# A change to a kernel

A Trainium2 kernel in raw Bass. Each change is traced through the code before it is run; then its result is given, and at the end why.

## The inputs

From the reference program:

~~~python
D_MODEL = 1024
BATCH = 1
SEQ = 256
DEPTH = 2
HEAD_DIM = 64
MLA_HEADS = D_MODEL // 2 // HEAD_DIM
MLA_NOPE = 64
MLA_ROPE = 32
MLA_QK = MLA_NOPE + MLA_ROPE
MLA_V = HEAD_DIM
Q_LORA = 3 * D_MODEL // 8
KV_LORA = D_MODEL // 4
ROPE_THETA = 10000.0
Q_BLOCK = 128
DIL_HEADS = D_MODEL // 2 // HEAD_DIM
DIL_HD = HEAD_DIM
DIL_PATTERNS = ((128, 1), (512, 4), (2048, 16))
DIL_Q_BLOCK = 64
N_BUCKETS = 32
MAX_DIST = 1024
MIX_WIDTH = MLA_HEADS * MLA_V + DIL_HEADS * DIL_HD
IN_SPLITS = (Q_LORA, KV_LORA, MLA_ROPE, DIL_HEADS * DIL_HD, DIL_HEADS * DIL_HD, DIL_HEADS * DIL_HD)
IN_WIDTH = sum(IN_SPLITS)
D_FF = 2816
CONV_W = 3
EPS = 1e-6
GRID_W = 64
CTX_LEN = 256
ATTN_W = D_MODEL // 2
N_Q_HEADS = ATTN_W // HEAD_DIM
N_KV_HEADS = max(1, N_Q_HEADS // 4)
GQA_GROUP = N_Q_HEADS // N_KV_HEADS
KV_W = N_KV_HEADS * HEAD_DIM
ROPE_AXIS_DIM = HEAD_DIM // 2
FOURIER_W = D_MODEL // 4
FOURIER_GROUPS = 4
FOURIER_GROUP_DIM = FOURIER_W // FOURIER_GROUPS
HYENA_BANDS = 16
def setup_inputs(seed=0):
    out = dict(first_inputs(seed))
    for name, value in second_inputs(seed + 1).items():
        if name != "x":
            out[name + "_2"] = value
    return out
def setup_inputs(seed=0):
    import zlib
    import numpy as np
    out = dict(_drawn_inputs(seed))
    spreads = {}
    factors = {'attn_norm': 7.655,
     'g_cq': 8.0,
     'g_ckv': 8.0,
     'g_mla_q': 8.0,
     'g_mla_k': 8.0,
     'g_dil_q': 8.0,
     'g_dil_k': 8.0,
     'conv_b': 5.238,
     'g_pre_mix_2': 3.54,
     'g_post_mix_2': 16.594,
     'g_post_ffn_2': 20.339,
     'g_q_2': 8.0,
     'g_k_2': 8.0,
     'b_hy_conv_2': 30.431,
     'hy_b1_2': 6.263,
     'hy_fr1_2': 8.0,
     'hy_b2_2': 4.174,
     'hy_fr2_2': 8.0,
     'b_ffn_conv_2': 7.129,
     'g_pre_ffn_2': 3.62}
    for name, (base, spread) in spreads.items():
        noise = np.random.default_rng([zlib.crc32(name.encode()), seed]).standard_normal(out[name].shape)
        drawn = base * np.exp(spread * noise) if base else spread * noise
        out[name] = jnp.asarray(drawn.astype(out[name].dtype))
    for name, factor in factors.items():
        out[name] = (out[name] * factor).astype(out[name].dtype)
    return out
~~~

## The kernel

This version passes the check below. Parts that the changes do not touch are left out, as marked.

~~~python
from contextlib import ExitStack
import numpy as np
import concourse.bass as bass
from concourse import mybir
F32 = mybir.dt.float32
I32 = mybir.dt.int32
FR = mybir.dt.float32r
ALU = mybir.AluOpType
ACT = mybir.ActivationFunctionType
AX_X = mybir.AxisListType.X
P = 128
SEQ, D, L = 256, 1024, 2
KD = D // P
NT = SEQ // P
HEADS, HD, MQK, ROPE = 8, 64, 96, 32
QL, KVL = 384, 256
# ... lines 17 to 33 left out
COLS = [("attn_norm", 16), ("ffn_norm", 16), ("g_cq", 6), ("g_ckv", 4), ("g_dil_q", 2), ("g_dil_k", 2),
# ... lines 35 to 38 left out
HALF = ("g_dil_q", "g_dil_k", "hy_b1_2", "hy_fr1_2", "hy_b2_2", "hy_fr2_2")
COL = {}
_at = 0
for _n, _r in COLS:
    COL[_n] = _at
    _at += _r
NCOLS = _at
NGRP = (NCOLS + P - 1) // P
def constants():
# ... lines 48 to 77 left out
    hot = np.zeros((33, 512))
    hot[buck, np.arange(512)] = 1.0
    cnt = (n <= 64) * 1 + ((n % 4 == 0) & (n <= 256)) * 1 + ((n % 16 == 0) & (n <= 1024)) * 1
    hot[32] = np.where(cnt > 0, np.log(np.maximum(cnt, 1)), -1e30)
# ... lines 82 to 89 left out
def build(nc, A, out, known):
    ctx = ExitStack()
    def sb(name, shape, dt=F32):
# ... lines 93 to 95 left out
    with ctx:
# ... lines 97 to 102 left out
        colp = sb("colp", [P, NGRP * P])
# ... lines 104 to 107 left out
        ss = sb("ss", [P, 64])
        rr = sb("rr", [P, 64])
# ... lines 110 to 115 left out
        posi = sb("posi", [P, 2], mybir.dt.int32)
        posf = sb("posf", [P, 2])
        csil = sb("csil", [P, 2, 8])
# ... lines 119 to 125 left out
        def w_at(off, *shape):
            n = int(np.prod(shape))
            v = W[:, off:off + n]
            names = "abcde"[:len(shape)]
            return v.rearrange("p (%s) -> p %s" % (" ".join(names), " ".join(names)),
                               **{c: s for c, s in zip(names[:-1], shape[:-1])}) if len(shape) > 1 else v
# ... lines 132 to 139 left out
        stage = w_at(8192, NGRP, P)
        toep = w_at(0, HEADS, TOEP)
        rcs = w_at(3072, 2, NT, 16)
# ... lines 143 to 176 left out
        V_full = sem("V_full")
        V_free = sem("V_free")
# ... lines 179 to 182 left out
        cond_silu = sem("cond_silu")
# ... lines 184 to 196 left out
        latent_norm = sem("latent_norm")
        mla_heads = sem("mla_heads")
        modulation_ready = sem("modulation_ready")
        ones_written = sem("ones_written")
# ... lines 201 to 203 left out
        rope_in = sem("rope_in")
        row_max = sem("row_max")
        rows_in = sem("rows_in")
        rows_normalised = sem("rows_normalised")
        silu_done = sem("silu_done")
        sine_arg = sem("sine_arg")
        sine_done = sem("sine_done")
        sum_of_squares = sem("sum_of_squares")
        table_in = sem("table_in")
        table_out = sem("table_out")
        table_spread = sem("table_spread")
        vector_step = sem("vector_step")
        x_in = sem("x_in")
# ... lines 217 to 236 left out
        def mark(cat, *key, by=1):
            count[cat] = count.get(cat, 0) + by
            marks[(cat,) + key] = count[cat]
            if cat in ("V_free", "S_free"):
                marks[(cat,) + key] = marks[("n", cat[0]) + key] + 1
            return by
        def at(cat, *key):
            return known.get((cat,) + key, 1)
        def bank(kind, *key):
            n = known.get(("n", kind) + key, 0)
            return (PSV if kind == "V" else PSS)[:, n % 4, :]
# ... lines 248 to 251 left out
        lat = view(S2, 3200, NT, QL + KVL)
# ... lines 253 to 260 left out
        def col(name, k, rows=P):
# ... lines 262 to 295 left out
        def add_ffn(wu, wd, ph):
            first_piece[ph, "up"] = len(pieces)
            for j in range(NJ):
                add_tiles(kt_cols(wu, j * P, P), kt_cols(wu, DFF + j * P, P))
            first_piece[ph, "down"] = len(pieces)
            for j in range(0, NJ, 2):
# ... lines 302 to 310 stand in the diff
                for h in range(2):
                    add_raw(A["w_mod_2"][l, h * D // 2:(h + 1) * D // 2, :], 512 * c, 512)
        for l in range(L):
            ph = ("b1", l)
            wi = A["w_in"][l]
            add_mod(0, MOD1[l]["start"])
# ... lines 317 to 320 left out
            add_mod(0, MOD1[l]["latent"])
            for c in range(2):
                add_raw(A["w_uq"][l], 384 * c, 384)
# ... lines 324 to 329 left out
        for l in range(L):
# ... lines 331 to 341 left out
            add_mod(1, MOD2[l]["ffn"])
            add_ffn(A["w_up_2"][l], A["w_down_2"][l], ph)
            add_mod(1, MOD2[l]["end"])
        def slot_view(i):
            kin, n, _ = chunks[i]
            return ring[:, i % SLOTS, 0:kin * n].rearrange("p (k n) -> p k n", k=kin)
        def piece_views(p):
            i, (ks, cs), _ = pieces[p]
            k, n = ks.stop - ks.start, cs.stop - cs.start
            hi, lo = (t[:, p % PIECES, 0:k * n].rearrange("p (k n) -> p k n", k=k) for t in (wH, wL))
            return slot_view(i)[:, ks, cs], hi, lo
        def same_section(p, q):
            while pieces[q][2] != pieces[p][2]:
# ... lines 355 to 363 stand in the diff
        bands = {0: view(xs[:, 2:4, :].rearrange("p a b -> p (a b)"), 0, 5, TOEP), 5: w_at(16512, 3, TOEP)}
        flip = w_at(17664, P)
        H0 = 5376
# ... lines 367 to 431 left out
        def _(pe):
# ... lines 433 to 436 left out
            def open_(kind, *key):
                n = nth[kind]
                nth[kind] += 1
                marks[("n", kind) + key] = n
                if n >= 4:
                    pe.wait_ge(FREE[kind], n - 3)
                return (PSV if kind == "V" else PSS)[:, n % 4, :]
            def mm(o, a, b, start=True, stop=True):
                return pe.matmul(o, a, b, start=start, stop=stop, skip_group_check=True)
# ... lines 446 to 568 left out
            def hyena_filter(l, part):
                ph = ("filter", l)
                hw1, hw2, hw3 = hws[l]
                if part == 0:
                    pe.wait_ge(block2_in, at("block2_in", "all"))
                    mm(open_("V", ph, "h1")[0:64, 0:SEQ], hw1, zt).then_inc(V_full, mark("V_full", ph, "h1"))
                if part == 1:
                    pe.wait_ge(sine_done, at("sine_done", ph, 1))
                    mm(open_("V", ph, "h2")[0:64, 0:SEQ], hw2, h1[0:64, :]).then_inc(V_full, mark("V_full", ph, "h2"))
                if part == 2:
                    pe.wait_ge(sine_done, at("sine_done", ph, 2))
                    for t in range(NT):
                        mm(open_("V", ph, "h3", t), h2[0:64, t * P:(t + 1) * P], hw3).then_inc(V_full, mark("V_full", ph, "h3", t))
# ... lines 582 to 592 left out
            def ffn(ph, ntok, tiles, act):
# ... lines 594 to 598 left out
                banks = [(t, h, "VS"[t % 2], open_("VS"[t % 2], ph, "down", t, h)) for t in tiles for h in range(2)]
# ... lines 600 to 604 left out
                    if j == NJ - 1:
                        ins.then_inc(FULL[kind], mark(kind + "_full", ph, "down", t, h))
            pe.wait_ge(ident_in, at("ident_in", "all"))
# ... lines 608 to 621 stand in the diff
                modulation(0, MOD1[l]["latent"])
                for kin, base, off in ((3, 0, 0), (2, 3, QL)):
                    for t in range(NT):
                        pe.wait_ge(latent_norm, at("latent_norm", ph, base, t))
                        transposes("VS"[t], (ph, "lat", base, t),
                                   [(lat[:, t, off + k * P:off + (k + 1) * P], slice(k * P, k * P + P)) for k in range(kin)])
                for base, kin, n in ((0, 3, 384), (3, 2, 512)):
                    pe.wait_ge(V_free, at("V_free", ph, "lat", base, 0))
                    pe.wait_ge(S_free, at("S_free", ph, "lat", base, 1))
                    for c in range(2):
                        if base == 0 or c == 0:
# ... lines 633 to 649 left out
                if l == 0:
                    pe.wait_ge(table_spread, at("table_spread", "all"))
                    for h in range(HEADS):
                        src = bands[0][:, h, :] if h < 5 else bands[5][:, h - 5, :]
                        mm(open_("V", "band", h)[:, 0:TOEP], flip, src).then_inc(V_full, mark("V_full", "band", h))
# ... lines 655 to 662 left out
                have_features(ph + ("ffn",), range(NT))
                ffn(ph, SEQ, range(NT), act1)
            for l in range(L):
# ... lines 666 to 669 left out
                def gate_rows(which):
                    for v in range(nt // 2):
                        pe.wait_ge(gate_diag, at("gate_diag", ph, which, v))
                        for h in range(2):
                            b = open_("V", ph, "gate", which, v, h)
# ... lines 675 to 683 stand in the diff
                for m in range(6):
                    tile_split(ntok, ph, "hy", m)
                wf = chunk()
                for s in range(nt // 2):
                    for t in range(NT):
                        pe.wait_ge(FREE["VS"[t]], at("VS"[t] + "_free", ph, "kvf", 2 * s + t))
                    for f in range(2):
                        b = open_("S", ph, "fl", s, f)
                        accum(b[:, :], [(ft[:, 2 * s + t, f * P:(f + 1) * P], foul[:, t, :]) for t in range(NT)], "S", (ph, "fl", s, f))
                    pe.wait_ge(S_free, at("S_free", ph, "fl", s, 1))
                    b = open_("S", ph, "fd", s)
# ... lines 695 to 734 left out
                modulation(1, MOD2[l]["ffn"])
                to_features(ph + ("ffn",), range(nt))
                gate_rows(1)
# ... lines 738 to 748 stand in the diff
                    if who == "pe":
                        sp.wait_ge(used, n)
                    else:
                        sp.wait_ge(piece_split, n)
                v = slot_view(i)
                for (ks, cs), src in parts:
                    sp.dma_start(v[:, ks, cs], src).then_inc(loaded[i % SLOTS], 16)
        def ffn_products(gp, ph, ntok, act):
            def product(j):
                gp.wait_ge(silu_done, at("silu_done", ph, j))
                if j == 0 and ph[0] == "b1":
# ... lines 760 to 781 left out
        def _(gp):
            def load(o, i, cat, *key):
                gp.dma_start(o, i).then_inc(SEM[cat], mark(cat, *key, by=16))
            gp.memset(ones[:, :], 1.0).then_inc(ones_written, mark("ones_written", "all"))
            gp.memset(ones33[:, :], 1.0).then_inc(ones_written, mark("ones_written", "all"))
            gp.memset(stage[:, NGRP - 1, :], 0.0).then_inc(ones_written, mark("ones_written", "all"))
            gp.wait_ge(ones_written, at("ones_written", "all"))
# ... lines 789 to 795 left out
            for l in range(L):
                if l:
                    gp.wait_ge(mla_heads, at("mla_heads", ("b1", l - 1)))
                for j, nm in enumerate(("g_mla_q", "g_mla_k")):
                    load(gq1[:, j, :], A[nm][l:l + 1, :].to_broadcast([P, MQK]), "gain1_in", l)
                if l == 0:
                    gp.wait_ge(V_free, at("V_free", "table"))
                    load(tab_dram, tabrow, "table_out", "all")
                    gp.wait_ge(table_out, at("table_out", "all"))
# ... lines 805 to 807 left out
                if l == L - 1:
                    gp.wait_ge(V_free, at("V_free", ("b1", l), "out", 1, 1))
# ... lines 810 to 815 left out
                    for t in range(NT):
                        load(xs[:, 2 + t, :], A["ctx_2"][0, t * P:(t + 1) * P, :], "block2_in", "all")
                    for f in range(L):
                        for j, nm in enumerate(("g_q_2", "g_k_2")):
                            load(gq2[:, f, j, :], A[nm][f:f + 1, :].to_broadcast([P, HD]), "block2_in", "all")
                ffn_products(gp, ("b1", l), SEQ, act1)
            for l in range(L):
                ffn_products(gp, ("b2", l), SEQ if l == L - 1 else 512, act2)
            gp.wait_ge(residual_updated, at("residual_updated", ("b2", L - 1), "ffn", 1))
            for t in range(NT):
                load(out[0, t * P:(t + 1) * P, :], xs[:, t, :], "out_stored", "all")
            gp.wait_ge(out_stored, at("out_stored", "all"))
# ... lines 828 to 834 stand in the diff
                return 1
            def told(cat, *key):
                by = mark(cat, *key)
                newest[0], newest[1] = SEM[cat], marks[(cat,) + key]
                return by
            def wrap(x, k, r):
                v.tensor_scalar(k, x, INV2PI, MAGIC, ALU.mult, ALU.add).then_inc(vector_step, step())
                v.wait_ge(vector_step, steps[0])
                v.tensor_scalar(k, k, MAGIC, None, ALU.subtract).then_inc(vector_step, step())
                v.wait_ge(vector_step, steps[0])
                src = x
                for c in (C1, C2, C3):
                    v.scalar_tensor_tensor(r, k, -c, src, ALU.mult, ALU.add).then_inc(vector_step, step())
                    v.wait_ge(vector_step, steps[0])
                    src = r
                return v.tensor_scalar(r, r, PI_IN, -PI_IN, ALU.min, ALU.max)
            def rms(dst, sums, n, scale=None):
                v.wait_ge(newest[0], newest[1])
                v.wait_ge(vector_step, steps[0])
                x, y, t = nwt[0:P, 0, 0:size(dst)], dst, nwt[0:P, 1, 0:size(dst)]
                if len(dst.shape) == 3:
                    x, t = (a.rearrange("p (t h) -> p t h", h=dst.shape[2]) for a in (x, t))
                v.tensor_scalar(x, sums, n * EPS, None, ALU.add).then_inc(vector_step, step())
                v.wait_ge(vector_step, steps[0])
                v.tensor_scalar(t.bitcast(I32), x.bitcast(I32), 1, None, ALU.logical_shift_right).then_inc(vector_step, step())
                v.wait_ge(vector_step, steps[0])
                v.tensor_scalar(y.bitcast(I32), t.bitcast(I32), -1.0, 1597463007.0, ALU.mult, ALU.add).then_inc(vector_step, step())
                v.wait_ge(vector_step, steps[0])
                for _ in range(3):
                    v.tensor_tensor(t, y, y, ALU.mult).then_inc(vector_step, step())
                    v.wait_ge(vector_step, steps[0])
                    v.scalar_tensor_tensor(t, t, -0.5, x, ALU.mult, ALU.mult).then_inc(vector_step, step())
                    v.wait_ge(vector_step, steps[0])
                    v.scalar_tensor_tensor(y, t, 1.5, y, ALU.add, ALU.mult).then_inc(vector_step, step())
                    v.wait_ge(vector_step, steps[0])
                if scale is not None:
                    v.tensor_scalar(dst, dst, scale, None, ALU.mult).then_inc(vector_step, step())
                    v.wait_ge(vector_step, steps[0])
# ... lines 873 to 881 left out
            def split_out(dst, src, cat, *key):
                k, c = dst
                v.tensor_copy(hH[:, k, c], src).then_inc(vector_step, step())
                v.wait_ge(vector_step, steps[0])
                return v.tensor_tensor(hL[:, k, c], src, hH[:, k, c].bitcast(F32), ALU.subtract).then_inc(SEM[cat], told(cat, *key))
            def to_features(ph, tiles, gain, shift=None, mod=(0, ()), before=None):
                tiles = list(tiles)
                for i in range(len(tiles) + 2):
                    if i < len(tiles):
                        t = tiles[i]
                        if before:
                            before(t)
# ... lines 894 to 899 stand in the diff
                        t = tiles[i - 1]
                        if i >= 3:
                            v.wait_ge(feat_split, at("feat_split", ph, tiles[i - 3]))
                        v.wait_ge(V_full, at("V_full", ph, "hT", t))
                        b = bank("V", ph, "hT", t)
                        for k in range(4):
                            o, src = raw_h[:, t % 2, k, :], b[:, k * P:(k + 1) * P]
                            if shift:
                                ins = v.tensor_scalar(o, src, gain(k, t), shift(k, t), ALU.mult, ALU.add)
                            else:
                                ins = v.tensor_scalar(o, src, gain(k, t), None, ALU.mult)
# ... lines 911 to 916 left out
            def add_down(ph):
                def add(t):
                    if t >= NT:
                        return
                    for h in range(2):
# ... lines 922 to 924 left out
                        v.tensor_tensor(x, x, b[:, :], ALU.add).then_inc(FREE["VS"[t]], told("VS"[t] + "_free", ph, "down", t, h))
                return add
            def attention(ph, units):
                n = len(units)
                for i in range(n + 4):
                    if i < n:
                        u = units[i]
                        g = u["nseg"]
                        if u["bias"] is not None:
# ... lines 934 to 939 left out
                            src = sc(i)
                        else:
                            v.wait_ge(S_full, at("S_full", ph, "score", i))
                            src = bank("S", ph, "score", i)
# ... lines 944 to 978 left out
                        v.tensor_copy(mrow[:, :], bank("V", "modrow", l, cs[i])[0:2, :]).then_inc(V_free, told("V_free", "modrow", l, cs[i]))
# ... lines 980 to 982 left out
                    v.tensor_tensor(modc[:, l, :, 4 * c:4 * c + 4], bank("V", "modcol", l, c)[:, 0:8].rearrange("p (m v) -> p v m", v=2),
                                    colp[:, m:m + 4].unsqueeze(1).to_broadcast([P, 2, 4]), ALU.add).then_inc(V_free, told("V_free", "modcol", l, c))
            def hyena_filter(l, part):
                ph = ("filter", l)
                if part < 2:
# ... lines 988 to 990 left out
                    v.tensor_scalar(ha[0:64, :], bank("V", ph, h)[0:64, 0:SEQ], col(bn, l, 64), col(fn, l, 64),
                                    ALU.add, ALU.mult).then_inc(V_free, told("V_free", ph, h))
                    v.wait_ge(V_free, at("V_free", ph, h))
                    wrap(ha[0:64, :], hk[0:64, :], ha[0:64, :]).then_inc(sine_arg, told("sine_arg", ph, part + 1))
                if part == 2:
                    v.wait_ge(block2_in, at("block2_in", "all"))
                    for t in range(NT):
                        v.wait_ge(V_full, at("V_full", ph, "h3", t))
                        v.tensor_tensor(hfil[:, t, :], bank("V", ph, "h3", t), decay[:, t, :], ALU.mult).then_inc(V_free, told("V_free", ph, "h3", t))
                    v.wait_ge(V_free, at("V_free", ph, "h3", 1))
                    v.tensor_tensor(hsum[:, :, :], hfil[:, :, 0:HYW], hfil[:, :, HYW:512], ALU.add).then_inc(vector_step, step())
                    v.tensor_tensor(hdif[:, :, :], hfil[:, :, 0:HYW], hfil[:, :, HYW:512], ALU.subtract).then_inc(vector_step, step())
# ... lines 1003 to 1013 left out
                        v.tensor_copy(KFL[l][:, f_, :, :], bank("V", ph, "KF", f_).rearrange("p (r c) -> p r c", r=2)).then_inc(V_free, told("V_free", ph, "KF", f_))
            def ffn_taps(ph, ntok, wname, l):
                for j in range(NJ):
# ... lines 1017 to 1019 left out
                    for g in range(2):
# ... lines 1021 to 1025 left out
                        taps(b[g], cbuf(2 * j + g)[:, 0:ntok], ntok, col(wname, l * 132 + u), None, True).then_inc(vector_step, step())
# ... lines 1027 to 1030 left out
                        taps(b[g], cbuf(2 * j + g)[:, 0:ntok], ntok, None, col(wname, l * 132 + 88 + u), False).then_inc(V_free, told("V_free", ph, "up", j, g))
            def rotate(x1, x2, c, s, tmp):
                v.tensor_tensor(tmp[0], x1, c, ALU.mult)
                v.tensor_tensor(tmp[1], x2, s, ALU.mult)
                v.tensor_tensor(tmp[2], x2, c, ALU.mult)
                v.tensor_tensor(tmp[3], x1, s, ALU.mult).then_inc(vector_step, step())
# ... lines 1037 to 1067 stand in the diff
                v.tensor_copy(lat[:, 0, 0:QL], b[:, 0:QL]).then_inc(V_free, told("V_free", ph, "in", 0, 0))
                splits_to(first_piece[ph, "in", 1] + 3)
                v.wait_ge(V_full, at("V_full", ph, "in", 1, 0))
                b = bank("V", ph, "in", 1, 0)
                v.tensor_copy(lat[:, 0, QL:QL + KVL], b[:, 0:KVL])
                v.tensor_copy(qk[:, 0, 8:16, 64:96], b[:, KVL:KVL + ROPE].unsqueeze(1).to_broadcast([P, 8, ROPE])).then_inc(V_free, told("V_free", ph, "in", 1, 0))
                for c in range(3):
                    splits_to(first_piece[ph, "in", 2 + c] + 3)
                    v.wait_ge(V_full, at("V_full", ph, "in", 2 + c, 0))
                    b = bank("V", ph, "in", 2 + c, 0)
# ... lines 1078 to 1089 stand in the diff
                    b = bank("V", ph, "lat", base, 0)
                    for k in range(kin):
                        ins = v.tensor_scalar(latT[:, base + k, 0:P], b[:, k * P:(k + 1) * P], col(nm, l * kin + k), None, ALU.mult)
                    ins.then_inc(V_free, told("V_free", ph, "lat", base, 0))
# ... lines 1094 to 1096 left out
                    v.tensor_copy(qk[:, 0, 4 * c:4 * c + 4, :], b[:, 0:384].rearrange("p (h d) -> p h d", h=4)).then_inc(V_free, told("V_free", ph, "lift", 0, c, 0))
# ... lines 1098 to 1101 left out
                    v.tensor_copy(vh[:, 0, 4 * c:4 * c + 4, :], bh[:, :, 64:128]).then_inc(V_free, told("V_free", ph, "lift", 3, c, 0))
                v.wait_ge(head_squares, at("head_squares", ph, "dil"))
                v.tensor_reduce(hr[:, 0:32].rearrange("p (k h) -> p k h", k=8), sqd.rearrange("p k (h d) -> p k h d", h=4),
                                    AX_X, ALU.add).then_inc(vector_step, step())
# ... lines 1106 to 1108 left out
                v.tensor_scalar(hk_, hk_, float(np.sqrt(HD)), None, ALU.mult).then_inc(vector_step, step())
# ... lines 1110 to 1114 left out
                v.wait_ge(newest[0], newest[1])
                v.wait_ge(vector_step, steps[0])
                v.tensor_reduce(hr[:, 0:32], sq_heads.rearrange("p (h d) -> p h d", h=32), AX_X, ALU.add).then_inc(vector_step, step())
                v.wait_ge(vector_step, steps[0])
                rms(hr[:, 0:32], hr[:, 0:32], MQK)
                v.tensor_scalar(hk_, hk_, float(np.sqrt(MQK)), None, ALU.mult).then_inc(vector_step, step())
                v.wait_ge(vector_step, steps[0])
                v.tensor_tensor(x, x, hr[:, 0:32].unsqueeze(2).to_broadcast([P, 32, MQK]), ALU.mult).then_inc(vector_step, step())
                v.wait_ge(vector_step, steps[0])
                v.wait_ge(gain1_in, at("gain1_in", l))
                for j in range(2):
                    x = qk[:, :, 8 * j:8 * j + 8, :]
                    v.tensor_tensor(x, x, gq1[:, j, :].unsqueeze(1).unsqueeze(1).to_broadcast([P, NT, 8, MQK]), ALU.mult).then_inc(vector_step, step())
                v.wait_ge(vector_step, steps[0])
                v.wait_ge(sine_done, at("sine_done", "rope"))
# ... lines 1130 to 1148 left out
                        v.tensor_copy(toep[:, h, :], bank("V", "band", h)[:, 0:TOEP]).then_inc(V_free, told("V_free", "band", h))
                attention(ph, units1)
                for c in range(2):
                    splits_to(first_piece[ph, "out", c] + 3, 0 if c else 2)
                    for t in range(NT if c == 0 else 0):
# ... lines 1154 to 1156 left out
                        v.tensor_tensor(x, x, b[:, :], ALU.add).then_inc(V_free, told("V_free", ph, "out", c, t))
                def add_out(t):
                    v.wait_ge(V_full, at("V_full", ph, "out", 1, t))
                    x = xs[:, t, 512:D]
                    v.tensor_tensor(x, x, bank("V", ph, "out", 1, t), ALU.add).then_inc(V_free, told("V_free", ph, "out", 1, t))
# ... lines 1162 to 1165 left out
            for l in range(L):
# ... lines 1167 to 1170 left out
                if l == 0:
                    v.wait_ge(block2_in, at("block2_in", "all"))
# ... lines 1173 to 1175 left out
                for w, (pre, post) in enumerate((("g_pre_mix_2", "g_post_mix_2"), ("g_pre_ffn_2", "g_post_ffn_2"))):
                    gcols = [colp[:, COL[n] + 8 * l:COL[n] + 8 * l + 8].unsqueeze(1).to_broadcast([P, 2, 8]) for n in (pre, post)]
                    v.scalar_tensor_tensor(modg[:, w, :, :], modc[:, l, :, 24 * w + 8:24 * w + 16], 1.0, gcols[0], ALU.add, ALU.mult).then_inc(vector_step, step())
                    v.tensor_tensor(gac[:, w, :, :], modc[:, l, :, 24 * w + 16:24 * w + 24], gcols[1], ALU.mult).then_inc(vector_step, step())
                v.wait_ge(vector_step, steps[0])
                v.tensor_copy(posf[:, 0:1], modg[:, 0, 0, 0:1]).then_inc(modulation_ready, told("modulation_ready", ph))
                v.wait_ge(vector_step, steps[0])
                def gate_rows(w):
                    for s in range(nt // 2):
                        if s:
                            v.wait_ge(V_full, at("V_full", ph, "gate", w, s - 1, 1))
                        for k in range(KD):
                            ins = v.tensor_scalar(diag[:, k, :], ident[:, :], gac[:, w, s, k:k + 1], None, ALU.mult)
                        ins.then_inc(gate_diag, told("gate_diag", ph, w, s))
                        for h in range(2):
                            v.wait_ge(V_full, at("V_full", ph, "gate", w, s, h))
                            b = bank("V", ph, "gate", w, s, h)
                            v.tensor_copy(gg[:, s, h * 512:(h + 1) * 512], b[:, :]).then_inc(V_free, told("V_free", ph, "gate", w, s, h))
                def post(stage_, tiles):
                    for t in tiles:
                        v.wait_ge(sum_of_squares, at("sum_of_squares", ph, "post", stage_, t))
                        rms(rr[:, 4 + t:5 + t], ss[:, 4 + t:5 + t], D, SQD)
# ... lines 1198 to 1206 stand in the diff
                    b = bank("V", ph, "q", t)
                    v.tensor_copy(bqk[:, t, 0:8, :].rearrange("p (j g) d -> p g j d", g=2),
                                       b[:, :].rearrange("p (g j d) -> p g j d", g=2, d=HD)).then_inc(V_free, told("V_free", ph, "q", t))
# ... lines 1210 to 1218 left out
                for m in range(6):
# ... lines 1220 to 1224 left out
                    taps(b, c, ntok, col("w_hy_conv_2", 18 * l + m), None, True).then_inc(vector_step, step())
# ... lines 1226 to 1233 left out
                for t0, t1, h0, h1_ in parts:
                    n, nh = t1 - t0, h1_ - h0
                    h_ = hr[:, 0:40].rearrange("p (t h) -> p t h", t=4)[:, t0:t1, h0:h1_]
                    v.tensor_reduce(h_, sqb[:, t0:t1, h0:h1_, :], AX_X, ALU.add).then_inc(vector_step, step())
# ... lines 1238 to 1240 left out
                    v.tensor_scalar(hk_, hk_, float(np.sqrt(HD)), None, ALU.mult).then_inc(vector_step, step())
                    v.wait_ge(vector_step, steps[0])
                    x = bqk[:, t0:t1, h0:h1_, :]
                    v.tensor_tensor(x, x, h_.unsqueeze(3).to_broadcast([P, n, nh, HD]), ALU.mult).then_inc(vector_step, step())
                    v.wait_ge(vector_step, steps[0])
                    for j, hs in ((0, (0, 8)), (1, (8, 10))):
                        if hs[0] >= h0:
                            x = bqk[:, t0:t1, hs[0]:hs[1], :]
                            v.tensor_tensor(x, x, gq2[:, l, j, :].unsqueeze(1).unsqueeze(1).to_broadcast([P, n, hs[1] - hs[0], HD]), ALU.mult).then_inc(vector_step, step())
# ... lines 1250 to 1268 left out
                    v.tensor_copy(uT.rearrange("p t c -> p (t c)"), b[:, :]).then_inc(V_free, told("V_free", ph, "uT", s))
# ... lines 1270 to 1298 left out
                    v.tensor_copy(bqT[:, 0:4, t * P:(t + 1) * P], b[:, :].rearrange("p (k n) -> p k n", k=4)).then_inc(V_free, told("V_free", ph, "bqT", t))
# ... lines 1300 to 1306 left out
                            v.tensor_copy(mixo[:, t, c * 512:(c + 1) * 512], b[:, :]).then_inc(V_free, told("V_free", ph, "out", c, t))
# ... lines 1308 to 1319 left out
                        v.tensor_copy(mixo[:, t, h * 512:(h + 1) * 512], b[:, :]).then_inc(V_free, told("V_free", ph, "down", t, h))
# ... lines 1321 to 1324 left out
        def _(ac):
# ... lines 1326 to 1363 left out
            def attention(ph, units):
                n = len(units)
                for i in range(n + 2):
                    if i < n:
# ... lines 1368 to 1371 left out
                        src = sc(i)
                        if u["bias"] is None:
                            ac.wait_ge(S_full, at("S_full", ph, "score", i))
                            src = bank("S", ph, "score", i)
# ... lines 1376 to 1390 left out
            def ffn_centre(ph, ntok, wname, bname, l):
                for j in range(NJ + 1):
                    if ph == ("b1", L - 1) and j - 1 in FILTER_AT:
                        f, part = FILTER_AT[j - 1]
                        if part < 2:
                            ac.wait_ge(sine_arg, at("sine_arg", ("filter", f), part + 1))
                            ac.activation((h1, h2)[part][0:64, :], ha[0:64, :], ACT.Sin).then_inc(sine_done, mark("sine_done", ("filter", f), part + 1))
# ... lines 1398 to 1408 left out
                            ac.activation(cbuf(2 * j + g)[:, 0:ntok], b[:, 0:ntok], ACT.Identity,
                                              scale=col(wname, l * 132 + 44 + u), bias=col(bname, l * 44 + u)).then_inc(centre_tap, mark("centre_tap", ph, j, g))
                    if j >= 1:
# ... lines 1412 to 1443 stand in the diff
                copy(lat[:, 1, 0:QL], b[:, 0:QL]).then_inc(S_free, mark("S_free", ph, "in", 0, 1))
                splits_to(first_piece[ph, "in", 1] + 3)
                ac.wait_ge(S_full, at("S_full", ph, "in", 1, 1))
                b = bank("S", ph, "in", 1, 1)
                copy(lat[:, 1, QL:QL + KVL], b[:, 0:KVL])
# ... lines 1449 to 1455 left out
                for base, off, n in ((0, 0, QL), (3, QL, KVL)):
                    for t in range(NT):
                        ac.wait_ge(FREE["VS"[t]], at("VS"[t] + "_free", ph, "in", 1 if base else 0, t))
# ... lines 1459 to 1462 left out
                for kin, base, nm in ((3, 0, "g_cq"), (2, 3, "g_ckv")):
                    ac.wait_ge(S_full, at("S_full", ph, "lat", base, 1))
# ... lines 1465 to 1467 left out
                    ins.then_inc(S_free, mark("S_free", ph, "lat", base, 1))
# ... lines 1469 to 1581 left out
def kernel(**inputs):
# ... lines 1583 to 1588 left out
    for _ in range(2):
        nc = _bacc.Bacc("TRN2", target_bir_lowering=False, num_devices=1)
        A = {n[3:]: nc.dram_tensor(n, a.shape, mybir.dt.from_np(a.dtype), kind="ExternalInput").ap() for n, a in arrays.items()}
# ... lines 1592 to 1595 left out
~~~

## The check

Each version is built for the chip and then run in the instruction-level simulator with its race detector on. The run must end, and the outputs must be finite and agree with the reference within bounds. A version can fail by a data race, a semaphore race, a deadlock, NaN or inf, wrong values, a read of memory that it has not written, or a refusal by the build. The simulator fills memory that was never written with NaN and refuses most reads of bytes that still belong to an earlier tile. The race detector takes semaphore waits and drains, with what follows from them, as order. Queue order serves between TensorE's matmuls and transposes, except in the row-tile case below; on another engine it does not order a compute instruction's write after an earlier compute instruction's read, whatever the distance. It also counts as data races, when nothing orders them, two engines on one PSUM bank and 32-partition quadrant, reads included; two matmuls from different row tiles of one tiling mode into one bank and quadrant; and two Pool instructions in which different Q7 cores both read or both write the same 16 partitions, the cores being counted from each operand's start partition. A wait on an engine's compute instruction covers its earlier compute instructions. Most reads of SBUF or PSUM bytes last written under another tensor's name are refused, padding included.

## Change 1, to the kernel above

~~~diff
--- before.py
+++ after.py
@@ -302,9 +302,9 @@
                 r = wd[j * P:(j + 2) * P, :].rearrange("(k p) n -> p k n", p=P)
                 halves = [(slice(k, k + 1), slice(0, D)) for k in range(2)]
                 add_split(2, D, [(halves[k], r[:, k:k + 1, :]) for k in range(2)], halves)
-        MOD1 = [{"start": [], "latent": [0], "heads": [1, 2], "ffn": [3, 4]},
-                {"start": [5, 6], "latent": [7], "heads": [8, 9], "ffn": [10, 11]}]
-        MOD2 = [{"start": [0, 1], "heads": [2], "ffn": [3, 4, 5, 6, 7], "end": [8, 9, 10, 11]},
+        MOD1 = [{"start": [], "latent": [], "heads": [0, 1, 2], "ffn": [3, 4]},
+                {"start": [5, 6], "latent": [], "heads": [7, 8, 9], "ffn": [10, 11]}]
+        MOD2 = [{"start": [0, 1, 2], "heads": [3, 4], "ffn": [5, 6, 7, 8], "end": [9, 10, 11]},
                 {"start": [], "heads": [], "ffn": [], "end": []}]
         def add_mod(l, cs):
             for c in cs:
@@ -355,9 +355,9 @@
                 q -= 1
             return q
         relb = ones33[0:33, 0:HEADS]
-        hot = w_at(12032, 512)[0:33, :]
+        hot = w_at(13568, 512)[0:33, :]
         tabrow = w_at(17792, 512)[0:HEADS, :]
-        invf = w_at(12544, 16)
+        invf = w_at(14080, 16)
         sarg = view(S2, 0, 2, NT, 16)
         sar2 = view(S2, 64, 2, NT, 16)
         sar3 = view(S2, 128, 2, NT, 16)
@@ -608,14 +608,15 @@
             pe.wait_ge(rows_in, at("rows_in", "all"))
             for g in range(0, NGRP, 4):
                 transposes("V", ("cols", g), [(stage[:, g + k, :], slice(k * P, k * P + P)) for k in range(min(4, NGRP - g))])
-            pe.wait_ge(table_in, at("table_in", "all"))
-            pe.wait_ge(ones_written, at("ones_written", "all"))
-            ins = mm(open_("V", "table")[0:HEADS, 0:512], relb, hot)
-            ins.then_inc(V_full, mark("V_full", "table"))
             for l in range(L):
                 ph = ("b1", l)
                 modulation(0, MOD1[l]["start"])
                 to_features(ph + ("mix",), range(NT))
+                if l == 0:
+                    pe.wait_ge(table_in, at("table_in", "all"))
+                    pe.wait_ge(ones_written, at("ones_written", "all"))
+                    ins = mm(open_("V", "table")[0:HEADS, 0:512], relb, hot)
+                    ins.then_inc(V_full, mark("V_full", "table"))
                 have_features(ph + ("mix",), range(NT))
                 for i, n in enumerate((QL, KVL + ROPE, 512, 512, 512)):
                     project_split(range(NT), [n] * NT, (ph, "in", i))
@@ -675,9 +676,9 @@
                             for k in range(4):
                                 ins = mm(b[:, k * P:(k + 1) * P], ones[:, :], diag[:, 4 * h + k, :])
                             ins.then_inc(V_full, mark("V_full", ph, "gate", which, v, h))
-                gate_rows(0)
                 modulation(1, MOD2[l]["start"])
                 to_features(ph + ("mix",), range(4))
+                gate_rows(0)
                 have_features(ph + ("mix",), range(4))
                 project_split(range(nt), [512] * nt, (ph, "q"))
                 project_split(range(4), [512] * nt + [256] * (4 - nt), (ph, "kvf"))
@@ -738,11 +739,28 @@
                 have_features(ph + ("ffn",), range(nt))
                 ffn(ph, ntok, range(nt), act2)
                 modulation(1, MOD2[l]["end"])
+        def parameter_rows(eng, half):
+            eng.wait_ge(ones_written, at("ones_written", "all"))
+            n = 0
+            for name, rows in COLS:
+                dims = " ".join("abc"[:len(A[name].shape)])
+                w = 64 if name in HALF else P
+                src = A[name].rearrange(f"{dims} -> ({dims})").rearrange("(r n) -> r n", n=w)
+                r = 0
+                while r < rows:
+                    g, p0 = divmod(COL[name] + r, P)
+                    k = min(rows - r, P - p0)
+                    for c in range(0, P, w):
+                        n += 1
+                        if n % 2 == half:
+                            eng.dma_start(stage[p0:p0 + k, g, c:c + w], src[r:r + k, :]).then_inc(rows_in, mark("rows_in", "all", by=16))
+                    r += k
         @block.sync
         def _(sp):
             sp.dma_start(xs[:, 0, :], A["x"][0, 0:P, :]).then_inc(x_in, mark("x_in", "all", by=16))
             sp.dma_start(xs[:, 1, :], A["x"][0, P:SEQ, :]).then_inc(x_in, mark("x_in", "all", by=16))
             sp.dma_start(ident[:, :], A["k_ident"]).then_inc(ident_in, mark("ident_in", "all", by=16))
+            parameter_rows(sp, 0)
             for i, (kin, n, parts) in enumerate(chunks):
                 if i >= SLOTS:
                     who, n = freed[i - SLOTS]
@@ -828,7 +846,7 @@
         @block.vector
         def _(v):
             steps = [0]
-            newest = [V_free, 1]
+            newest = [x_in, at("x_in", "all")]
             def step():
                 steps[0] += 1
                 mark("vector_step", steps[0])
@@ -894,6 +912,9 @@
                         v.wait_ge(sum_of_squares, at("sum_of_squares", ph, t))
                         rms(rr[:, t:t + 1], ss[:, t:t + 1], D)
                         v.tensor_scalar(xn[:, t % 2, :], xs[:, t, :], rr[:, t:t + 1], SQD, ALU.mult, ALU.mult).then_inc(rows_normalised, told("rows_normalised", ph, t))
+                    if i == 1 and ph == ("b1", 0, "mix"):
+                        columns()
+                        v.wait_ge(V_free, at("V_free", "cols", 4))
                     if i == 1:
                         modulation(*mod)
                     if 1 <= i <= len(tiles):
@@ -1037,31 +1058,35 @@
                 v.wait_ge(vector_step, steps[0])
                 v.tensor_tensor(x1, tmp[0], tmp[1], ALU.subtract).then_inc(vector_step, step())
                 return v.tensor_tensor(x2, tmp[2], tmp[3], ALU.add)
-            for g in range(0, NGRP, 4):
-                n = min(4, NGRP - g) * P
-                v.wait_ge(V_full, at("V_full", "cols", g))
-                v.tensor_copy(colp[:, g * P:g * P + n], bank("V", "cols", g)[:, 0:n]).then_inc(V_free, told("V_free", "cols", g))
-            v.wait_ge(V_full, at("V_full", "table"))
-            v.tensor_copy(tabrow, bank("V", "table")[0:HEADS, :]).then_inc(V_free, told("V_free", "table"))
-            v.wait_ge(rope_in, at("rope_in", "all"))
-            v.tensor_copy(posf[:, :], posi[:, :]).then_inc(vector_step, step())
-            v.wait_ge(vector_step, steps[0])
-            for t in range(NT):
-                v.tensor_scalar(sar2[:, 0, t, :], invf, posf[:, t:t + 1], None, ALU.mult).then_inc(vector_step, step())
-            v.wait_ge(vector_step, steps[0])
-            f = "p a b -> p (a b)"
-            wrap(sar2[:, 0, :, :].rearrange(f), sar3[:, 0, :, :].rearrange(f), sarg[:, 1, :, :].rearrange(f)).then_inc(vector_step, step())
-            v.wait_ge(vector_step, steps[0])
-            v.tensor_scalar(sarg[:, 0, :, :], sarg[:, 1, :, :], 0.5, None, ALU.mult).then_inc(sine_arg, told("sine_arg", "rope"))
-            v.wait_ge(sine_done, at("sine_done", "rope"))
-            v.tensor_tensor(rcs[:, 0, :, :], rcs[:, 0, :, :], rcs[:, 0, :, :], ALU.mult).then_inc(vector_step, step())
-            v.wait_ge(vector_step, steps[0])
-            v.tensor_scalar(rcs[:, 0, :, :], rcs[:, 0, :, :], -2.0, 1.0, ALU.mult, ALU.add).then_inc(vector_step, step())
+            def columns(*_):
+                for g in range(0, NGRP, 4):
+                    n = min(4, NGRP - g) * P
+                    v.wait_ge(V_full, at("V_full", "cols", g))
+                    v.tensor_copy(colp[:, g * P:g * P + n], bank("V", "cols", g)[:, 0:n]).then_inc(V_free, told("V_free", "cols", g))
+            def table_and_angles():
+                v.wait_ge(V_full, at("V_full", "table"))
+                v.tensor_copy(tabrow, bank("V", "table")[0:HEADS, :]).then_inc(V_free, told("V_free", "table"))
+                v.wait_ge(rope_in, at("rope_in", "all"))
+                v.tensor_copy(posf[:, :], posi[:, :]).then_inc(vector_step, step())
+                v.wait_ge(vector_step, steps[0])
+                for t in range(NT):
+                    v.tensor_scalar(sar2[:, 0, t, :], invf, posf[:, t:t + 1], None, ALU.mult).then_inc(vector_step, step())
+                v.wait_ge(vector_step, steps[0])
+                f = "p a b -> p (a b)"
+                wrap(sar2[:, 0, :, :].rearrange(f), sar3[:, 0, :, :].rearrange(f), sarg[:, 1, :, :].rearrange(f)).then_inc(vector_step, step())
+                v.wait_ge(vector_step, steps[0])
+                v.tensor_scalar(sarg[:, 0, :, :], sarg[:, 1, :, :], 0.5, None, ALU.mult).then_inc(sine_arg, told("sine_arg", "rope"))
+                v.wait_ge(sine_done, at("sine_done", "rope"))
+                v.tensor_tensor(rcs[:, 0, :, :], rcs[:, 0, :, :], rcs[:, 0, :, :], ALU.mult).then_inc(vector_step, step())
+                v.wait_ge(vector_step, steps[0])
+                v.tensor_scalar(rcs[:, 0, :, :], rcs[:, 0, :, :], -2.0, 1.0, ALU.mult, ALU.add).then_inc(vector_step, step())
             v.wait_ge(x_in, at("x_in", "all"))
             for l in range(L):
                 ph = ("b1", l)
                 to_features(ph + ("mix",), range(NT), lambda k, t: col("attn_norm", l * 8 + k), mod=(0, MOD1[l]["start"]),
                             before=add_down(("b1", l - 1)) if l else None)
+                if l == 0:
+                    table_and_angles()
                 splits_to(first_piece[ph, "in", 0] + 3)
                 v.wait_ge(V_full, at("V_full", ph, "in", 0, 0))
                 b = bank("V", ph, "in", 0, 0)
@@ -1078,12 +1103,12 @@
                     o = (dqk[:, 0, 0:8, :], dqk[:, 0, 8:16, :], dvh[:, 0, :, :])[c]
                     v.tensor_copy(o, b[:, :].rearrange("p (h d) -> p h d", h=8)).then_inc(V_free, told("V_free", ph, "in", 2 + c, 0))
                 for base, off, n in ((0, 0, QL), (3, QL, KVL)):
+                    c = 8 + (2 if base else 0)
+                    v.wait_ge(sum_of_squares, at("sum_of_squares", ph, "lat", base, 1))
+                    rms(rr[:, c:c + 2], ss[:, c:c + 2], n)
                     for t in range(NT):
-                        v.wait_ge(sum_of_squares, at("sum_of_squares", ph, "lat", base, t))
-                        c = 8 + (2 if base else 0) + t
-                        rms(rr[:, c:c + 1], ss[:, c:c + 1], n)
                         x = lat[:, t, off:off + n]
-                        v.tensor_scalar(x, x, rr[:, c:c + 1], float(np.sqrt(n)), ALU.mult, ALU.mult).then_inc(latent_norm, told("latent_norm", ph, base, t))
+                        v.tensor_scalar(x, x, rr[:, c + t:c + t + 1], float(np.sqrt(n)), ALU.mult, ALU.mult).then_inc(latent_norm, told("latent_norm", ph, base, t))
                 modulation(0, MOD1[l]["latent"])
                 for kin, base, nm in ((3, 0, "g_cq"), (2, 3, "g_ckv")):
                     v.wait_ge(V_full, at("V_full", ph, "lat", base, 0))
@@ -1198,9 +1223,9 @@
                         v.scalar_tensor_tensor(mixo[:, t, :], mixo[:, t, :], rr[:, 4 + t:5 + t], gg[:, t // 2, :], ALU.mult, ALU.mult).then_inc(vector_step, step())
                         v.wait_ge(vector_step, steps[0])
                         v.tensor_tensor(xs[:, t, :], xs[:, t, :], mixo[:, t, :], ALU.add).then_inc(residual_updated, told("residual_updated", ph, stage_, t))
-                gate_rows(0)
                 to_features(ph + ("mix",), range(4), lambda k, t: modg[:, 0, t // 2, k:k + 1],
                             lambda k, t: modc[:, l, t // 2, k:k + 1], (1, MOD2[l]["start"]))
+                gate_rows(0)
                 splits_to(first_piece[ph, "q"] + 3)
                 for t in range(0, nt, 2):
                     v.wait_ge(V_full, at("V_full", ph, "q", t))
@@ -1412,32 +1437,21 @@
                         ac.wait_ge(V_free, at("V_free", ph, "up", j - 1, 1))
                         o = cbuf(2 * (j - 1))[:, 0:ntok]
                         ac.activation(o, o, ACT.Silu).then_inc(silu_done, mark("silu_done", ph, j - 1))
-            ac.wait_ge(ones_written, at("ones_written", "all"))
-            for name, rows in COLS:
-                dims = " ".join("abc"[:len(A[name].shape)])
-                w = 64 if name in HALF else P
-                src = A[name].rearrange(f"{dims} -> ({dims})").rearrange("(r n) -> r n", n=w)
-                r = 0
-                while r < rows:
-                    g, p0 = divmod(COL[name] + r, P)
-                    k = min(rows - r, P - p0)
-                    for c in range(0, P, w):
-                        ac.dma_start(stage[p0:p0 + k, g, c:c + w], src[r:r + k, :]).then_inc(rows_in, mark("rows_in", "all", by=16))
-                    r += k
-            ac.wait_ge(V_free, at("V_free", "cols", 4))
-            ac.activation(csil[:, :, :].rearrange("p a b -> p (a b)"), colp[:, COL["c_2"]:COL["c_2"] + 16], ACT.Silu).then_inc(cond_silu, mark("cond_silu", "all"))
-            ac.wait_ge(sine_arg, at("sine_arg", "rope"))
-            ac.activation(rcs[:, :, :, :].rearrange("p a b c -> p (a b c)"), sarg.rearrange("p a b c -> p (a b c)"), ACT.Sin).then_inc(sine_done, mark("sine_done", "rope"))
+            parameter_rows(ac, 1)
             ac.wait_ge(x_in, at("x_in", "all"))
             for l in range(L):
                 ph = ("b1", l)
                 for t in range(NT):
                     if l:
                         ac.wait_ge(FREE["VS"[t]], at("VS"[t] + "_free", ("b1", l - 1), "down", t, 1))
-                    elif t == 0:
-                        ac.wait_ge(sine_done, at("sine_done", "rope"))
                     sumsq(xs[:, t, :], D, t, ph + ("mix",), t)
+                if l == 0:
+                    ac.wait_ge(V_free, at("V_free", "cols", 4))
+                    ac.activation(csil[:, :, :].rearrange("p a b -> p (a b)"), colp[:, COL["c_2"]:COL["c_2"] + 16], ACT.Silu).then_inc(cond_silu, mark("cond_silu", "all"))
                 to_features(ph + ("mix",), range(NT), lambda k, t: col("attn_norm", l * 8 + k))
+                if l == 0:
+                    ac.wait_ge(sine_arg, at("sine_arg", "rope"))
+                    ac.activation(rcs[:, :, :, :].rearrange("p a b c -> p (a b c)"), sarg.rearrange("p a b c -> p (a b c)"), ACT.Sin).then_inc(sine_done, mark("sine_done", "rope"))
                 splits_to(first_piece[ph, "in", 0] + 3)
                 ac.wait_ge(S_full, at("S_full", ph, "in", 0, 1))
                 b = bank("S", ph, "in", 0, 1)
~~~

### Trace

1. The hunks, in order.
   - `MOD1`/`MOD2`: modulation column chunks move between phases. This touches the raw weight chunks, `mrow`, `modc` and the V banks.
   - `hot`, `invf`: W columns 12032..12544 and 12544..12560 become 13568..14080 and 14080..14096.
   - PE prologue: the table matmul moves behind `to_features` of ("b1",0,"mix").
   - PE, block 2: `gate_rows(0)` moves behind `modulation` and `to_features`.
   - New `parameter_rows`: the row DMAs into `stage` are shared between SP and ACT, on `rows_in`.
   - Vector: `newest` starts as `[x_in, at("x_in", "all")]`.
   - Vector `to_features`: `columns()` is called at i == 1, with a V_free wait.
   - Vector prologue becomes `columns` and `table_and_angles`, the latter after the first `to_features`.
   - Latent norm: one `rms` over two columns of `rr`/`ss`.
   - Vector, block 2: `gate_rows(0)` moves behind `to_features`.
   - ACT: half the row DMAs; the SiLU goes after `sumsq`, the Sin after `to_features`, and the `sine_done` wait goes.

2. Modulation lists. Is each column still made once, before use? `MOD1` gives 0,1,2,3,4 in layer 0 and 5,6 / 7,8,9 / 10,11 in layer 1: twelve. `MOD2[0]` gives 0,1,2 / 3,4 / 5..8 / 9,10,11: twelve. Producer and consumer take the same lists by the same names, as in `add_mod(0, MOD1[l]["latent"])` and `modulation(0, MOD1[l]["latent"])`, so chunk order follows PE order wherever the lines are printed. Empty lists already occurred ("start": []), and lists of five too. Layer 0 of block 2 reads `modc[:, 0]`, complete after block 1; layer 1 reads `modc[:, 1]`, complete at "end". Closed.

3. V bank numbers. V_free marks are n + 1, so Vector must free banks in PE's opening order. PE: cols 0 (n=0), cols 4 (n=1), hT 0 (n=2), hT 1 (n=3), table (n=4, waits V_free >= 1), then "in". Vector: `columns()` frees n=0 and 1 at i == 1, before hT 0; hT 0 follows in that trip and hT 1 at i = 2; `table_and_angles` then frees the table and "in",0 follows. The orders agree. The last group being 4 fits `at("V_free", "cols", 4)`, which is 2.

4. Does the first `to_features` deadlock? Vector at i = 0 needs `sum_of_squares` for t=0, which ACT produces after `x_in`; ACT no longer waits for the Sin first. `xn[:,0]` is written. At i = 1 `xn[:,1]` is written, then Vector waits for V_full of cols 0. PE needs `ident_in` and `rows_in` for that. SP and ACT issue the rows after `ones_written`, whose three increments come from Pool memsets that wait for nothing. ACT reaches its SiLU after the two `sumsq` and waits V_free >= 2, which `columns()` supplies. ACT then runs its `to_features`, and only afterwards waits for `sine_arg`; Vector raises that after its own `to_features`. Vector then waits `sine_done`, which ACT gives. No edge returns. PE's table matmul waits `table_in` and `ones_written`, both from early Pool work.

5. The first `rms` runs with `steps[0]` at 0, so it waits `vector_step` >= 0, which holds at once. `newest` is `x_in` at its full 32, already awaited by Vector. Does the second `rms` race on `nwt`? `newest` is then `rows_normalised`, raised by the `xn` write, the last reader side of the first one. Closed by `v.wait_ge(newest[0], newest[1])`.

6. `colp` as a pointer scalar. The Trainium skill's Vector page warns that issue order does not make a read after a write safe on that engine. Here `v.wait_ge(V_free, at("V_free", "cols", 4))` stands between the copies and `gain(k, t)`. ACT's read of `attn_norm` follows its own wait on the same value. `columns` is defined below `to_features` in the text, but before the call. Fine.

7. `parameter_rows`: is each DMA issued exactly once? `n` counts every (row run, column half); SP takes even, ACT odd. Both wait for the memset of `stage[:, NGRP - 1, :]`. `mark` adds 16 in each block, the key's last value is the grand total, and the second build gives PE that total. The DMA page warns that intermediate counts prove nothing when DMAs share a semaphore; PE waits only for the full sum. Destinations are disjoint. Weight loads follow on SP's queue into `ring`, with no new wait on them beyond `ones_written`.

8. `sarg`, `sar2`, `sar3` occupy S2 columns 0..192. They are now written after `to_features`. Vector has by then waited `sum_of_squares`, so any ACT `sumsq` scratch there is finished. The old line `elif t == 0: ac.wait_ge(sine_done ...)` ordered ACT's `sumsq` after its Sin; does a later ACT write of those bytes lack it? The latent `sumsq` first waits V_free for ("in",0,0), raised by Vector after its `sine_done` wait, so order is inherited. `lat` begins at 3200, clear of the angles. `wrap` is waited on at each step, and the halving runs after its wait. Vector's read of `rcs` follows `sine_done`.

9. `rcs` (W 3072..3136) and `tabrow` (17792..18304) are written later than before. Previously `rcs` was live across `to_features` and the "in" projections, since rope reads it afterwards, and `tabrow` was read by Pool's DMA with no wait on `to_features`. Neither can share live feature bytes without failing earlier. The final `rcs` step is unwaited at once, but the latent `rms` waits `vector_step` before rope.

10. `hot` and `invf` now live through `to_features`. Printed W users: `toep` 0..3072, `rcs`, `stage` from 8192, `bands[5]` 16512..17664, `flip`, `tabrow`. 13568..14096 meets none of them; `stage` would have to exceed 42 groups, whereas the last cols group starts at 4. The Pool loads use these names in left-out lines. Places of `xn`, `raw_h`, `hH`, `hL` and the `sumsq` scratch are left out.

11. `stage` is now still being read while `xn`, `nwt` and the `sumsq` scratch are written. If one of them lay at W 8192.., there would be a race; their declarations are left out, so nothing printed shows an overlap. `raw_h` writes come only after `columns()` on Vector and the cols-4 wait on ACT.

12. Latent `rms`: c is 8 or 10, the slice two wide, the old columns 8,9 and 10,11. ACT's `sumsq` runs t=0 then t=1, so waiting for t=1 covers both. ACT's t=1 sum does not need `latent_norm`. `size(dst)` is 2 and the 2-D branch serves; `rr[:, c + t:c + t + 1]` picks the right column. `rms` ends behind a step wait.

13. `gate_rows(0)`: PE does modulation, hT, gate; Vector does modulation at i == 1, hT, gate. Bank order agrees. `diag` is rewritten for s=1 after V_full of s=0, and each layer's first write follows the earlier gate's V_full. `gac` was waited on before `modulation_ready`. PE already ran `gate_rows(1)` straight after `to_features`, so `diag` beside live features is not a new layout on PE.

14. No printed line yields a cycle, an unordered pair or a wrong value. The riskiest new access is `columns()` inside the pipelined loop and its `colp` reads, closed by the V_free wait on cols 4. The residual doubt is the left-out placement of `xn` and scratch against `stage` and `hot`, which would appear as a race. The forecast is a pass.

Verdict before the run: it passes the check (chance of passing: 77 in 100).

### Result

The version passed the check.

## Why change 1 passed

A near version failed with a data race:

~~~text
RaceCondition: Single-core race (core 0)
READ(colp) without proper synchronization with prior op WRITE(colp) which is DVE instruction #27, but this READ is only synchronized with DVE instructions through #25.
Prior Instruction I-11640 : DVE TensorCopy wait:S[V_full]>=1 out=[dt.float32@colp_set:[[1024, 128], [1, 512]]] in=[dt.float32@psv_set:[[2048, 128], [1, 512]]]  update:S[V_free]++1
[cut]
~~~

From that version to this one:

~~~diff
--- before.py
+++ after.py
@@ -303,7 +303,7 @@
                 halves = [(slice(k, k + 1), slice(0, D)) for k in range(2)]
                 add_split(2, D, [(halves[k], r[:, k:k + 1, :]) for k in range(2)], halves)
-        MOD1 = [{"start": [], "latent": [0], "heads": [1, 2], "ffn": [3, 4]},
-                {"start": [5, 6], "latent": [7], "heads": [8, 9], "ffn": [10, 11]}]
-        MOD2 = [{"start": [0, 1], "heads": [2], "ffn": [3, 4, 5, 6, 7], "end": [8, 9, 10, 11]},
+        MOD1 = [{"start": [], "latent": [], "heads": [0, 1, 2], "ffn": [3, 4]},
+                {"start": [5, 6], "latent": [], "heads": [7, 8, 9], "ffn": [10, 11]}]
+        MOD2 = [{"start": [0, 1, 2], "heads": [3, 4], "ffn": [5, 6, 7, 8], "end": [9, 10, 11]},
                 {"start": [], "heads": [], "ffn": [], "end": []}]
         def add_mod(l, cs):
@@ -356,7 +356,7 @@
             return q
         relb = ones33[0:33, 0:HEADS]
-        hot = w_at(12032, 512)[0:33, :]
+        hot = w_at(13568, 512)[0:33, :]
         tabrow = w_at(17792, 512)[0:HEADS, :]
-        invf = w_at(12544, 16)
+        invf = w_at(14080, 16)
         sarg = view(S2, 0, 2, NT, 16)
         sar2 = view(S2, 64, 2, NT, 16)
@@ -915,4 +915,5 @@
                     if i == 1 and ph == ("b1", 0, "mix"):
                         columns()
+                        v.wait_ge(V_free, at("V_free", "cols", 4))
                     if i == 1:
                         modulation(*mod)
~~~

The risk lies in moving the `colp` copies into the pipelined `to_features`. At i == 1 Vector calls `columns()`, which writes `colp`. In the same trip it uses `gain(k, t)`, a `colp` column, as the per-partition scalar. The line that keeps it right is `v.wait_ge(V_free, at("V_free", "cols", 4))`. Its value is 2, and it covers both copies, since a wait on an engine's compute instruction covers its earlier compute instructions.

The near version lacks that line, and its message fits. `rms` takes 12 Vector instructions and the `xn` write one, so two tiles make 26 and the first `colp` copy is #27. The message shows that copy as 512 columns waiting `V_full` at 1. The last step wait in the second `rms` reaches 13 + 12 = 25, exactly "only synchronized with DVE instructions through #25". The hT wait does not help: hT 0 and hT 1 are n = 2 and 3, so `open_` waits for no bank. The reader, not named, is likely Vector's `tensor_scalar` on hT; ACT waits for cols 4 itself.

The deciding rule is the check's: Vector queue order does not count here, only waits and drains. The Trainium skill's Vector page agrees for a chip only for two consecutive instructions: a scalar operand written just before can be read stale without a semaphore; it says that one intervening op removes this, and here the second `colp` copy stands between.

The trace in hindsight. The forecast was right. Step 6 decided it, naming the `V_free` wait between the copies and `gain(k, t)`; step 14 ranked it first. Step 5 is false where it calls the `xn` write "the last reader side of the first one": that write reads `xs` and `rr`, not `nwt`. The last reader of `nwt` is the closing `scalar_tensor_tensor` of the first `rms`, covered by its own `vector_step` wait, so the conclusion stands. Steps 10 and 11 rested on left-out placements, step 9 partly on inference. The message's 1024-wide `colp` gives 8 groups, so `stage` ends at 9216, far below 13568. The pass settles, for the simulator, the doubts over `stage`, `hot` and the scratch. Whether `hot` at 12032 would have failed is not shown: the near version kept it there, but its printed message is the `colp` race.

To carry over. When a copy that fills per-partition scalar columns is moved next to their first use on the Vector engine, check for a wait on the copy's own semaphore before that use, since earlier step waits reach only the instructions before it.
